# A change to a kernel

A Trainium2 kernel in raw Bass for eight cores. Each change is traced through the code before it is run; then its result is given, and at the end why.

## The inputs

From the reference program:

~~~python
D_MODEL = 1024
BATCH = 1
SEQ = 1024
DEPTH = 1
CHUNK = 64
PLE_DIM = 256
EPS = 1e-6
A_HEADS = 8
A_HEAD_DIM = 64
A_WIDTH = A_HEADS * A_HEAD_DIM
A_LOOKBACK = 8
A_BAND = A_LOOKBACK + 1
REL_CLIP = 128
N_REL = 2 * REL_CLIP + 1
B_HEADS = 4
B_KEY_DIM = 128
B_VAL_DIM = 128
B_QK_WIDTH = B_HEADS * B_KEY_DIM
B_V_WIDTH = B_HEADS * B_VAL_DIM
CONV_WIDTH = 4
B_CONV_CH = 2 * B_QK_WIDTH + B_V_WIDTH
D_FF = ((8 * D_MODEL // 3 + 255) // 256) * 256
N_BRANCH = 2
SPLIT_A = 3 * A_WIDTH
SPLIT_CONV = SPLIT_A + B_CONV_CH
SPLIT_Z = SPLIT_CONV + B_V_WIDTH
SPLIT_BETA = SPLIT_Z + B_HEADS
SPLIT_DECAY = SPLIT_BETA + B_HEADS
D_IN = SPLIT_DECAY + N_BRANCH * D_MODEL
kernel_name = "hybrid_chunked_attn_gated_deltanet_block"
_drawn_inputs = setup_inputs
def setup_inputs(seed: int = 0) -> dict:
    key = jax.random.key(seed)
    ks = jax.random.split(key, 24)
    f32 = jnp.float32
    def nrm(k, shape, scale):
        return jax.random.normal(k, shape, f32) * scale
    def gain(k, shape):
        return 1.0 + 0.1 * jax.random.normal(k, shape, f32)
    x = jax.random.normal(ks[0], (BATCH, SEQ, D_MODEL), f32)
    p = jax.random.normal(ks[1], (DEPTH, BATCH, SEQ, PLE_DIM), f32)
    g_mix = gain(ks[2], (DEPTH, D_MODEL))
    w_in = nrm(ks[3], (DEPTH, D_MODEL, D_IN), D_MODEL ** -0.5)
    conv_w = nrm(ks[4], (DEPTH, CONV_WIDTH, B_CONV_CH), CONV_WIDTH ** -0.5)
    a_log = jnp.log(jax.random.uniform(ks[5], (DEPTH, B_HEADS), f32, 1.0, 16.0))
    dt = jnp.exp(jax.random.uniform(ks[6], (DEPTH, B_HEADS), f32,
                                    np.log(1e-3), np.log(1e-1)))
    dt_bias = dt + jnp.log(-jnp.expm1(-dt))
    rel_bias = nrm(ks[7], (DEPTH, A_HEADS, N_REL), 0.1)
    w_onorm = gain(ks[8], (DEPTH, B_VAL_DIM))
    w_branch_a = nrm(ks[9], (DEPTH, A_WIDTH, D_MODEL), A_WIDTH ** -0.5)
    w_branch_b = nrm(ks[10], (DEPTH, B_V_WIDTH, D_MODEL), B_V_WIDTH ** -0.5)
    w_out = nrm(ks[11], (DEPTH, D_MODEL, D_MODEL), D_MODEL ** -0.5)
    g_ffn = gain(ks[12], (DEPTH, D_MODEL))
    w_gate_up = nrm(ks[13], (DEPTH, D_MODEL, 2 * D_FF), D_MODEL ** -0.5)
    w_down = nrm(ks[14], (DEPTH, D_FF, D_MODEL), D_FF ** -0.5)
    g_ple = gain(ks[15], (DEPTH, D_MODEL))
    w_ple_gate = nrm(ks[16], (DEPTH, D_MODEL, D_MODEL), D_MODEL ** -0.5)
    w_ple_proj = nrm(ks[17], (DEPTH, PLE_DIM, D_MODEL), PLE_DIM ** -0.5)
    g_final = gain(ks[18], (D_MODEL,))
    return {"x": x, "p": p, "g_mix": g_mix, "w_in": w_in, "conv_w": conv_w,
            "a_log": a_log, "dt_bias": dt_bias, "rel_bias": rel_bias, "w_onorm": w_onorm,
            "w_branch_a": w_branch_a, "w_branch_b": w_branch_b, "w_out": w_out,
            "g_ffn": g_ffn, "w_gate_up": w_gate_up, "w_down": w_down,
            "g_ple": g_ple, "w_ple_gate": w_ple_gate, "w_ple_proj": w_ple_proj,
            "g_final": g_final}
def setup_inputs(seed=0):
    import zlib
    import numpy as np
    out = dict(_drawn_inputs(seed))
    spreads = {}
    factors = {'rel_bias': 8.0, 'g_ple': 3.601}
    for name, (base, spread) in spreads.items():
        noise = np.random.default_rng([zlib.crc32(name.encode()), seed]).standard_normal(out[name].shape)
        drawn = base * np.exp(spread * noise) if base else spread * noise
        out[name] = __import__('jax').numpy.asarray(drawn.astype(out[name].dtype))
    for name, factor in factors.items():
        out[name] = (out[name] * factor).astype(out[name].dtype)
    return out
~~~

## The kernel

This version passes the check below. Parts that the changes do not touch are left out, as marked.

~~~python
import numpy as np
import concourse.bass as bass
from concourse import mybir
from contextlib import ExitStack
CORES, P, D = 8, 128, 1024
S = 1024
KT = D // P
HALF = KT // 2
TILES = S // P
OWN = S - P
A_HEADS, A_DIM, LOOKBACK, REL_CLIP, CHUNK = 8, 64, 8, 128, 64
PAIRS = A_HEADS // 2
WINDOW = 5 * P
OLD = S - WINDOW
HALFW = WINDOW // 2
VALUE_TILES = WINDOW // P
BANK = 512
B_HEADS, B_DIM, CONV = 4, 128, 4
FEATS = 2 * B_HEADS
Q_COLS = P + 4
SUB = 32
ROUNDS = TILES // 2
MATS = TILES * B_HEADS
D_FF = 2816
GROUP = 256
GROUPS = D_FF // GROUP
EPS = 1e-6
NEG = -1e30
C_IDENT, C_ONES, C_CUM, C_MASK, C_ONORM, C_FOLD = 0, P, 2 * P, 3 * P, 4 * P, 5 * P
N_CONST = C_FOLD + 8
P_GMIX, P_CONV = 0, KT
P_ALOG = P_CONV + 12 * CONV
P_DTB = P_ALOG + B_HEADS
P_EPS = P_DTB + B_HEADS
P_G8 = P_EPS + 4
N_PARAM = P_G8 + 8 * KT
THIRDS = ((0, OLD), (OLD, OLD + HALFW), (OLD + HALFW, S))
class Job:
    def __init__(self, kind, pieces, tokens=None, feature=None):
        self.kind, self.pieces, self.tokens, self.feature = kind, pieces, tokens, feature
        self.width = BANK if tokens is None else tokens[1] - tokens[0]
OWN_ORDER = (("conv_q", 0), ("key", 0), ("conv_q", 1), ("key", 1), ("query", 0), ("conv_q", 2), ("key", 2), ("query", 1),
# ... lines 43 to 45 left out
    def held(kind, feature, spans):
        nonlocal n
        for span in spans:
            jobs.append(Job(kind, [(n, k, k) for k in range(KT)], span, feature))
        n += 1
# ... lines 51 to 66 left out
JOBS, N_EARLY = early_jobs()
Z_JOB = next(j for j, job in enumerate(JOBS) if job.kind == "z")
FIRST_MID = JOBS[Z_JOB].pieces[0][0]
def late_jobs(first):
    jobs, order, n = {}, [], first
    def stream(name, start, end):
        nonlocal n
        jobs.setdefault(name, Job("tokens", [])).pieces.extend((n + (k - start) // 2, k % 2, k) for k in range(start, end))
        order.append((name, start, end))
        n += (end - start) // 2
    def halves(names):
        for part in range(2):
            for name in names:
                stream(name, part * HALF, (part + 1) * HALF)
# ... lines 81 to 96 left out
LATE, LATE_ORDER, N_BLOCKS = late_jobs(N_EARLY)
FIRST_LATE = LATE[("out", 0)].pieces[0][0]
N_WIDE = FIRST_MID
JOB_MARK, BLOCK_MARK, MARKED = {}, {}, set()
_count = 0
VALUE_JOBS = [j for j, job in enumerate(JOBS) if job.kind == "value"]
# ... lines 103 to 106 left out
def job_of(name):
    return LATE[name] if isinstance(name, tuple) else JOBS[name]
# ... lines 109 to 119 left out
EARLY_RAW, WIDE_RAW, EARLY_W, MID_W, LATE_W = 2, 1 + TILES, 3, 4, 5
OLD_W = EARLY_W + MID_W + LATE_W
FIRST_OLD = 2 * B_HEADS
RAW = EARLY_RAW + WIDE_RAW
MORE_AT = tuple(FIRST_LATE + n for n in (4,5,6,9,10,16))
RAW_SLOT = [n % EARLY_RAW if n < N_WIDE else (n - N_WIDE + EARLY_RAW) % RAW for n in range(MORE_AT[0])]
# ... lines 126 to 129 left out
def raw_slot(n):
    return RAW_SLOT[n]
def w_slot(n):
    if n < FIRST_OLD:
        return n % EARLY_W
    if n < FIRST_MID:
        return (2, 0, OLD_W, 1)[(n - FIRST_OLD) % (EARLY_W + 1)]
    if n < FIRST_LATE:
        turn = (n - FIRST_MID) % (MID_W + EARLY_W)
        return EARLY_W + turn if turn < MID_W else (turn - MID_W + 2) % EARLY_W
    turn = (n - FIRST_LATE) % (EARLY_W + LATE_W)
    if turn < LATE_W:
        return EARLY_W + MID_W + turn
    return (w_slot(FIRST_LATE - EARLY_W) + turn - LATE_W) % EARLY_W
def before(slot_of, n):
    users = [m for m in range(n) if slot_of(m) == slot_of(n)]
    return (users[-1] if users else None), len(users)
def weights_before(n):
    last = before(w_slot, n)[0]
    if w_slot(n) == OLD_W and last is None:
        return FIRST_OLD - 1
    if last is None and n >= FIRST_LATE:
        s = w_slot(n) - EARLY_W - MID_W
        return max(m for m in range(FIRST_LATE) if w_slot(m) - EARLY_W in (max(s - 1, 0), min(s, MID_W - 1)))
    if last is None and n >= FIRST_MID:
        return max(job.pieces[-1][0] for job in JOBS if job.kind in ("key", "value"))
    return last
RAW_BEFORE = [before(raw_slot, n) for n in range(N_BLOCKS)]
W_BEFORE = [weights_before(n) for n in range(N_BLOCKS)]
LAST_OLD = max(j for j, job in enumerate(JOBS) if job.tokens is not None and job.tokens[0] < OLD)
FIRST_IN_OLD = next(n for n in range(N_BLOCKS) if w_slot(n) == OLD_W)
def mark_before(n):
    return JOB_MARK[LAST_OLD] if n == FIRST_IN_OLD else BLOCK_MARK[W_BEFORE[n]]
def makeable(b):
    n = 0
    while n + 1 < N_BLOCKS and (W_BEFORE[n + 1] is None or W_BEFORE[n + 1] <= b):
        n += 1
    return n
FIRST_JOBS = 3
ATTENTION_SLOTS = A_HEADS + 2
# ... lines 170 to 187 left out
PIECES = steps_of_pieces()
ATTENTION0 = len(PIECES) - ATTENTION_SLOTS
ENDED = [[j for j, i in pieces if i == KT - 1] for pieces in PIECES]
_begun = [max((JOBS[j].pieces[i][0] for j, i in pieces), default=0) for pieces in PIECES]
BEGUN = [max(_begun[:n + 1]) for n in range(len(PIECES))]
CONV_JOBS = [j for j, job in enumerate(JOBS) if job.kind == "conv"]
LAST_THIRD = {JOBS[j].feature: n for n, j in enumerate(CONV_JOBS) if JOBS[j].tokens[1] == S}
CONV_FEATURES = [JOBS[j].feature for j, job in enumerate(JOBS)
                 if job.kind == "conv_q" or job.kind == "conv" and job.tokens[1] == S]
def bank_number(j):
    if j <= VALUE_JOBS[-1]:
        return (0, 4, 1, 5, 6)[JOBS[j].feature] if j in VALUE_JOBS else j % 4
    return (j - VALUE_JOBS[-1] - 1) % 2
ON_BANK_BEFORE = [max((m for m in range(j) if bank_number(m) == bank_number(j)), default=None) for j in range(len(JOBS))]
EMPTIED_BY_ACT = [job.kind in ("value", "z", "gate") for job in JOBS]
EMPTIED = [sum(1 for m in range(j + 1) if EMPTIED_BY_ACT[m] == EMPTIED_BY_ACT[j]) for j in range(len(JOBS))]
def end_of(j):
    return next((n for n, js in enumerate(ENDED) if j in js), -1)
HEAD_STEPS = (4, 6, 9, 12)
INVERSE0 = 15
SOLVES_AT = {15: 1, 16: 3, 17: 3, 18: 3, 19: 3, 20: 3, 21: 3, 22: 3, 23: 3, 24: 3, 25: 2}
TAPS_AT = {2: 31, 3: 37}
SILUS_AT = (24, 24, 39, 40)
# ... lines 211 to 214 left out
    def put(step, name, n=0):
        at.setdefault(step, []).append((name, n))
# ... lines 217 to 277 left out
STAGES = stages()
SILU_ORDER = []
# ... lines 280 to 282 left out
SILUS_OF_V = max(SILU_ORDER.index(f) for f in range(B_HEADS)) + 1
def count_before(name, step, place):
    return sum(1 for n in range(step + 1) for at, (what, _) in enumerate(STAGES[n])
               if what == name and (n < step or at < place))
WIDE_STEP = ATTENTION0 - 7
WEIGHTS_BY = []
# ... lines 289 to 294 left out
def weights_by(step):
    return WEIGHTS_BY[step] if step >= 0 else EARLY_W - 1
def raw_order():
    def freed(n):
        if n < N_WIDE:
            return next(s for s in range(len(PIECES)) if weights_by(s - 1) >= n - EARLY_RAW)
        t = n - N_WIDE - 1
        return LEVELS0 + 8 if t < 0 else RECURSION0 + 3 * t + (0 if t else 2)
    first = N_WIDE + WIDE_RAW
    return sorted(range(EARLY_RAW, first), key=lambda n: (freed(n), n)) + list(range(first, N_BLOCKS))
RAW_ORDER = raw_order()
def hybrid_block(nc, x_t, x_own, p_t, blocks, consts_d, params_d, gains_d, bias_d, out_d, gc_rows):
    f32, f32r = mybir.dt.float32, mybir.dt.float32r
    ALU, ACT, AX = mybir.AluOpType, mybir.ActivationFunctionType, mybir.AxisListType
    ctx = ExitStack()
    with ctx:
        BASE, K = 16512, 1024
        PAD = CONV - 1
        def at(name, shape, dt, offset):
            return nc.alloc_sbuf_tensor_at(name, shape, dt, offset=BASE + int(offset) + (64 if offset >= 104 * K else 0))
# ... lines 315 to 318 left out
        SQUARES_BY_DVE = (2, 5)
        SQUARE_SUMS = ((0, 1, 2), (2, 3, 3), (0, 2, 3), (4, 5, 4), (6, 7, 6))
# ... lines 321 to 331 left out
        qb = at("qb", [P, B_HEADS, P], f32, 20 * K)
        gcb = [at(f"gcb{n}", [P, TILES, P], f32, (114 + 4 * n) * K) for n in range(2)]
        dec7 = at("dec7", [P, B_HEADS, P], f32, 122 * K)
        squared = at("squared", [P, TILES, P], f32, 124 * K)
# ... lines 336 to 338 left out
        Y = at("Y", [P, SUB, SUB], f32, 118 * K)
# ... lines 340 to 342 left out
        ROUND = 2 * B_HEADS
# ... lines 344 to 346 left out
        def four(name, offset):
            return at(name, [P, B_HEADS, P], f32, offset * K)
# ... lines 349 to 359 left out
        mT = [at(f"mT{n}", [P, KT, P], f32r, (108 + 4 * n) * K) for n in range(2)]
        x_res = at("x_res", [P, D], f32, 18 * K)
        prod = [at(f"prod{n}", [P, BANK], f32, (96 + 2 * n) * K) for n in range(2)]
        merged = at("merged", [P, D], f32, 118 * K)
        out_sb = at("out_sb", [P, D], f32, 118 * K)
        hT = [at(f"hT{n}", [P, KT, P], f32r, (96 + 4 * n) * K) for n in range(2)]
        junk = at("junk", [P, D], f32, 104 * K)
        gains = [at(f"gain{n}", [P, D], f32, o * K) for n, o in enumerate((144, 0, 4))]
        xg = at("xg", [P, D], f32, 140 * K)
        sig = [at(f"sig{n}", [P, BANK], f32, (144 + 2 * n) * K) for n in range(2)]
        hidT = [[at(f"hidT{g}{n}", [P, 2, P], f32r, (148 + 2 * g + n) * K) for n in range(2)] for g in range(2)]
        hid = [at(f"hid{n}", [P, GROUP], f32, (156 + n) * K) for n in range(2)]
        sil = [at(f"sil{n}", [P, GROUP], f32, (158 + n) * K) for n in range(2)]
        p_raw = at("p_raw", [P, 2, P], f32, 160 * K)
        pT_ple = [at(f"pT_ple{n}", [P, 2, P], f32r, (161 + n) * K) for n in range(2)]
        consts = at("consts", [P, N_CONST], f32, 164 * K)
        off = [164 * K + 4 * N_CONST]
        def tiny(name, n):
            off[0] += (n * 4 + 31) // 32 * 32
            return at(name, [P, n], f32, off[0] - (n * 4 + 31) // 32 * 32)
        params = tiny("params", N_PARAM)
        gates8 = tiny("gates8", TILES * 8)
        (sp_a, sp_b, beta, g_log, neg_gc, gam, ngam, kds, g_end, gdiff, gc_sb, lb, c_b, c_w, c_k, ss, ln_ss, rk, rinv
         ) = (tiny(n, MATS) for n in
              "sp_a sp_b beta g_log neg_gc gam ngam kds g_end gdiff gc_sb lb c_b c_w c_k ss ln_ss rk rinv".split())
        rate, ssq, ln_q, rq, gam_q, sso, ln_o, ro = (tiny(n, 4) for n in "rate ssq ln_q rq gam_q sso ln_o ro".split())
        nmax, row_sum, r_sum = tiny("nmax", 2), tiny("row_sum", 4), tiny("r_sum", 2)
        rstd_tok, neg_own = tiny("rstd_tok", 40), tiny("neg_own", 8)
        ssx, ss_eps, ln_x, rstd_x = tiny("ssx", 8), tiny("ss_eps", 4), tiny("ln_x", 4), tiny("rstd_x", 4)
        assert off[0] <= 171 * K
        raw = [at(f"raw{s}", [P, 1024], f32, (171 + 4 * s) * K) for s in range(EARLY_RAW)]
        raw += [at(f"raw{EARLY_RAW + s}", [P, 1024], f32, (60 + 4 * s if s else 203) * K) for s in range(WIDE_RAW)]
        raw += [at(f"raw{RAW + s}", [P, 1024], f32, o * K) for s, o in enumerate((128, 132, 136, 8, 12, 124))]
        w_early = [[at(f"w{s}_{n}", [P, 1024], f32r, (179 + 8 * s + 4 * n) * K) for n in range(2)] for s in range(EARLY_W)]
        w_old = [at(f"wo{n}", [P, 1024], f32r, 4 * n * K) for n in range(2)]
        w_late = [[at(f"wl{s}_{n}", [P, 1024], f32r, (24 + 20 * n + 4 * s) * K) for n in range(2)] for s in range(LATE_W)]
        def w_part(n, a):
            s = w_slot(n)
            if s < EARLY_W:
                return w_early[s][a][:, :]
            if s < EARLY_W + MID_W:
                s -= EARLY_W
                return h_new[:, a, 2 * s:2 * s + 2, 0:BANK]
            if s == OLD_W:
                return w_old[a][:, :]
            return w_late[s - EARLY_W - MID_W][a][:, :]
        def w_columns(n, a, part):
            w = w_part(n, a)
            return w[:, part, :] if EARLY_W <= w_slot(n) < EARLY_W + MID_W else w[:, part * BANK:(part + 1) * BANK]
        def raw_block(n):
            r = raw[raw_slot(n)][:, :]
            return r.rearrange("p (k n) -> p k n", k=2) if EARLY_W <= w_slot(n) < EARLY_W + MID_W else r
        ident = consts[:, C_IDENT:C_IDENT + P]
        ones = consts[:, C_ONES:C_ONES + P]
        cum = consts[:, C_CUM:C_CUM + P]
        decay_mask = consts[:, C_MASK:C_MASK + P]
        onorm = consts[:, C_ONORM:C_ONORM + P]
        fold = consts[0:16, C_FOLD:C_FOLD + 8]
        eps_col = params[:, P_EPS:P_EPS + 1]
        acc2 = ctx.enter_context(nc.psum_tensor("acc2", [P, 2 * BANK], f32))
        pair_a = ctx.enter_context(nc.psum_tensor("pair_a", [P, 2 * BANK], f32))
        one2 = ctx.enter_context(nc.psum_tensor("one2", [P, 2 * BANK], f32))
        pair_b = ctx.enter_context(nc.psum_tensor("pair_b", [P, 2 * BANK], f32))
        acc = [acc2[:, n * BANK:(n + 1) * BANK] for n in range(2)]
        one = [one2[:, n * BANK:(n + 1) * BANK] for n in range(2)]
        banks = [*acc, pair_a[:, 0:BANK], pair_a[:, BANK:2 * BANK], *one, pair_b[:, BANK:2 * BANK]]
        def by_head(bank):
            return bank.rearrange("p (h i) -> p h i", i=P)
        def blocks_of(bank, n):
            return bank.rearrange("p (m i) -> p m i", i=n)
        tok_ps, kk_ps = by_head(one2[:, :]), by_head(pair_b[:, :])
        turn_ps, state_ps = by_head(one[0]), by_head(one[1])
        kq_ps, q_ps = by_head(pair_b[:, 0:BANK]), by_head(pair_b[:, BANK:2 * BANK])
        n32_ps = [blocks_of(pair_a[:, n * BANK:n * BANK + BANK // 2], SUB) for n in range(2)]
        u32_ps = [blocks_of(pair_a[:, n * BANK + BANK // 2:(n + 1) * BANK], SUB) for n in range(2)]
        n64_ps = u64_ps = blocks_of(pair_b[:, 0:BANK], 64)
        def sem(name):
            return ctx.enter_context(nc.semaphore(name))
        def sems(names):
            return [sem(n) for n in names.split()]
        params_loaded, consts_loaded, own_loaded, p_loaded, out_stored = sems(
            "params_loaded consts_loaded own_loaded p_loaded out_stored")
        x_loaded = [sem(f"x_loaded{k}") for k in range(KT)]
        raw_loaded = [sem(f"raw_loaded{s}") for s in range(RAW + len(MORE_AT))]
        mask_loaded = [sem(f"mask_loaded{s}") for s in range(2)]
        gain_loaded = [sem(f"gain_loaded{n}") for n in range(3)]
        gcb_loaded = [sem(f"gcb_loaded{s}") for s in range(2)]
        bias_loaded = [sem(f"bias_loaded{n}") for n in range(A_HEADS // 2)]
        gc_stored = sem("gc_stored")
        hi_made, lo_made, multiplied, emptied_dve, emptied_act = sems(
            "hi_made lo_made multiplied emptied_dve emptied_act")
        h_hi_made, h_lo_made, sq_act, sq_added, sum_ready, rstd_made, rows_made, cols_ready, cols_read = sems(
            "h_hi_made h_lo_made sq_act sq_added sum_ready rstd_made rows_made cols_ready cols_read")
        wg_zeroed, wg_hi, wg_made, g8_ready = sems("wg_zeroed wg_hi wg_made g8_ready")
        rate_made, decay_in, decay_ln, g_made, gc_ready, gc_read, gct_ready, gct_made, gc_done, gdiff_made = sems(
            "rate_made decay_in decay_ln g_made gc_ready gc_read gct_ready gct_made gc_done gdiff_made")
        tap_made, conv_made, silu_made = sems("tap_made conv_made silu_made")
        tok_ready, kk_ready, squares_made, ss_made, r_made, cb_made, dec_made, kdec_made, aT_made, diag_made, ck_made = sems(
            "tok_ready kk_ready squares_made ss_made r_made cb_made dec_made kdec_made aT_made diag_made ck_made")
        tt_made, inv_made, spread_made, spread_pool, t64_made, n32_ready, ns32_made, u32_ready, t32_made, n64_ready, ns64_made, u64_ready, tt_final = sems(
            "tt_made inv_made spread_made spread_pool t64_made n32_ready ns32_made u32_ready t32_made n64_ready ns64_made u64_ready tt_final")
        v_ready, vtok_made, ks_ready, R_made, tr_ready, w_made, ds_ready, kept_made, state_made = sems(
            "v_ready vtok_made ks_ready R_made tr_ready w_made ds_ready kept_made state_made")
        kq_ready, q_made, pT_made, qs_ready, oq_made, gamq_made, o_made, o_inv_made, o_normed, yb_made = sems(
            "kq_ready q_made pT_made qs_ready oq_made gamq_made o_made o_inv_made o_normed yb_made")
        sc_ready, sc_read, max_made, pr_made, prT_ready, prT_made, oa_ready, ya_made = sems(
            "sc_ready sc_read max_made pr_made prT_ready prT_made oa_ready ya_made")
        yT_ready, yT_hi, yT_lo, merged_made, mT_ready, mT_hi, mT_lo = sems(
            "yT_ready yT_hi yT_lo merged_made mT_ready mT_hi mT_lo")
        x_made, x_sq, xg_made, hT_ready, hT_hi, hT_lo, rstdx_made = sems(
            "x_made x_sq xg_made hT_ready hT_hi hT_lo rstdx_made")
        sil_made, hid_made, hidT_ready, hidT_hi, hidT_lo, p_hi, p_lo, sig_made, out_act, out_dve, merge_read, gate_made, z_made, quarter_ready = sems(
            "sil_made hid_made hidT_ready hidT_hi hidT_lo p_hi p_lo sig_made out_act out_dve merge_read gate_made z_made quarter_ready")
        def lo_wait(eng, n):
            eng.wait_ge(lo_made, n + 1)
        def make_hi(act, n):
            act.wait_ge(raw_loaded[raw_slot(n)], 16 * (RAW_BEFORE[n][1] + 1))
            if W_BEFORE[n] is not None:
                act.wait_ge(multiplied, mark_before(n))
            nc.scalar.activation(w_part(n, 0), raw_block(n), ACT.Copy).then_inc(hi_made, 1)
        def make_lo(dve, n):
            dve.wait_ge(hi_made, n + 1)
            nc.vector.tensor_tensor(w_part(n, 1), raw_block(n), w_part(n, 0).bitcast(f32), ALU.subtract).then_inc(lo_made, 1)
        class Ahead:
            def __init__(self, make):
                self.make, self.next = make, 0
            def to(self, last):
                while self.next <= min(last, N_BLOCKS - 1):
                    self.make(self.next)
                    self.next += 1
        def bank_of(j):
            return banks[bank_number(j)]
        def job_done(eng, name):
            eng.wait_ge(multiplied, JOB_MARK[name])
        def emptied(eng, j):
            eng.wait_ge(emptied_act if EMPTIED_BY_ACT[j] else emptied_dve, EMPTIED[j])
        def last_block(name, end=None):
            return LATE[name].pieces[-1 if end is None else end - 1][0]
        def lead(g):
            return (2, 2, 1)[g] if g < 3 else 4
        def tile_of(t):
            return slice(t * P, (t + 1) * P)
        def window(tokens):
            return slice(tokens[0] - OLD, tokens[1] - OLD)
        def half_of(c):
            return slice(c * BANK, (c + 1) * BANK)
        def col(a, t, h):
            return a[:, t * B_HEADS + h:t * B_HEADS + h + 1]
        def cols(a, t):
            return a[:, t * B_HEADS:(t + 1) * B_HEADS].unsqueeze(2).to_broadcast([P, B_HEADS, P])
        def of_head(a, h):
            return a[:, :].rearrange("p (t h) -> p h t", h=B_HEADS)[:, h, :]
        def mats(r):
            return slice(ROUND * r, ROUND * (r + 1))
        def quarter(n):
            return slice(SUB * n, SUB * (n + 1))
        def tap(f, w):
            return params[:, P_CONV + CONV * f + w:P_CONV + CONV * f + w + 1]
        def moved(buf, s):
            return buf[:, PAD - s:PAD - s + S].rearrange("p (t i) -> p t i", i=P)
        LOWER, UPPER = slice(0, 64), slice(64, P)
        block = ctx.enter_context(nc.Block())
        @block.sync
        def _(sp):
            sp.dma_start(params[:, :], params_d).then_inc(params_loaded, 16)
            sp.dma_start(raw[0][:, :], blocks[0]).then_inc(raw_loaded[0], 16)
            for k in range(KT):
                sp.dma_start(x_sb[:, k, :], x_t[k]).then_inc(x_loaded[k], 16)
            sp.dma_start(raw[1][:, :], blocks[1]).then_inc(raw_loaded[1], 16)
            sp.dma_start(consts[:, :], consts_d).then_inc(consts_loaded, 16)
            for n in RAW_ORDER:
                last = RAW_BEFORE[n][0]
                if n in MORE_AT:
                    s = MORE_AT.index(n)
                    if s == 5:
                        sp.wait_ge(yT_ready, 2)
                    else:
                        sp.wait_ge(sc_read, (4, 4, 5, A_HEADS, A_HEADS)[s])
                elif last is None:
                    t = n - N_WIDE - 1
                    if t < 0:
                        sp.wait_ge(spread_made, 1)
                        sp.wait_ge(spread_pool, ROUNDS - 1)
                    elif t == 0:
                        sp.wait_ge(tr_ready, 1)
                    else:
                        sp.wait_ge(R_made, t)
                    if t == TILES - 1:
                        sp.wait_ge(kq_ready, 1)
                else:
                    lo_wait(sp, last)
                sp.dma_start(raw[raw_slot(n)][:, :], blocks[n]).then_inc(raw_loaded[raw_slot(n)], 16)
            for c, made in ((0, out_act), (1, out_dve)):
                sp.wait_ge(made, 1)
                sp.dma_start(out_d[:, half_of(c)], out_sb[:, half_of(c)]).then_inc(out_stored, 16)
            sp.wait_ge(out_stored, 32)
        @block.gpsimd
        def _(pool):
            g = nc.gpsimd
            masks = consts_d[:, C_MASK:C_MASK + P].unsqueeze(1).to_broadcast([P, TILES, P])
            def load_gc(h):
                src = gc_rows.rearrange("(t h) i -> h t i", h=B_HEADS)[h].unsqueeze(0).to_broadcast([P, TILES, P])
                pool.dma_start(gcb[h % 2][:, :, :], masks).then_inc(mask_loaded[h % 2], 16)
                pool.wait_ge(mask_loaded[h % 2], 16 * (h // 2 + 1))
                pool.dma_start(gcb[h % 2][:, :, :], src, accum_op=ALU.add).then_inc(gcb_loaded[h % 2], 16)
            for step in range(ATTENTION0):
                for name, n in STAGES[step]:
                    if name == "gc":
                        pool.wait_ge(gc_stored, 16)
                        pool.wait_ge(consts_loaded, 16)
                        load_gc(0)
                        load_gc(1)
                    if name == "diag" and n < B_HEADS - 1:
                        pool.wait_ge(aT_made, n + 1)
                        if n + 2 < B_HEADS:
                            load_gc(n + 2)
                        for q in range(4):
                            g.tensor_copy(Lc[quarter(q), n::B_HEADS, :], aT_all[quarter(q), n::B_HEADS, quarter(q)])
                        pool.drain().then_inc(diag_made, 1)
                    if name == "spread":
                        if n == 0:
                            pool.wait_ge(tt_made, 1)
                            for T in T64:
                                g.memset(T[quarter(0), :, quarter(1)], 0.0)
                            pool.drain()
                        if n == 0:
                            pool.wait_ge(inv_made, 1)
                        else:
                            for q in range(4):
                                g.tensor_scalar(aT_all[quarter(q), mats(n), quarter(q)], TTc[quarter(q), mats(n), :], -1.0,
                                                None, ALU.mult)
                            pool.drain().then_inc(spread_pool, 1)
                        if n >= 2:
                            pool.wait_ge(n64_ready, n - 1)
                        g.tensor_copy(T64[n % 2][quarter(0), :, quarter(0)], Tc[quarter(0), mats(n), :])
                        g.tensor_copy(T64[n % 2][quarter(1), :, quarter(1)], Tc[quarter(1), mats(n), :])
                        pool.drain().then_inc(t64_made, 1)
        @block.scalar
        def _(act):
            A = nc.scalar.activation
            loaded = [None]
            def table(name):
                if loaded[0] != name:
                    nc.scalar.preload_act_table_set(name)
                    loaded[0] = name
            def log_exp():
                table("natural_log_exp_and_others")
            ahead = Ahead(lambda n: make_hi(act, n))
            def square_sums(src, scratch, sums):
                for h in range(B_HEADS):
                    A(scratch[:, h, :], src[:, h, :], ACT.Square, accum_out=sums[:, h:h + 1])
                act.drain()
            log_exp()
            act.wait_ge(params_loaded, 16)
            A(rate[:, :], params[:, P_ALOG:P_ALOG + B_HEADS], ACT.Exp).then_inc(rate_made, 1)
            act.wait_ge(wg_zeroed, 1)
            A(wg[:, :, 0:8], params[:, P_G8:].rearrange("p (k c) -> p k c", c=8), ACT.Copy).then_inc(wg_hi, 1)
            def square(k):
                A(sq[k][:, :], x_sb[:, k, :], ACT.Square).then_inc(sq_act, 1)
            ahead.to(0)
            for k in range(KT):
                act.wait_ge(x_loaded[k], 16)
                gain = params[:, P_GMIX + k:P_GMIX + k + 1]
                A(h_old[0][:, k, :], x_sb[:, k, 0:OLD], ACT.Copy, scale=gain).then_inc(h_hi_made, 1)
                A(h_new[:, 0, k, :], x_sb[:, k, OLD:S], ACT.Copy, scale=gain).then_inc(h_hi_made, 1)
                if k not in SQUARES_BY_DVE:
                    square(k)
            ahead.to(EARLY_W - 1)
            act.wait_ge(sum_ready, 1)
            A(rstd[:, :], pair_b[:, :], ACT.Ln, bias=eps_col, scale=1.0 / D)
            act.drain()
            A(rstd[:, :], rstd[:, :], ACT.Exp, scale=-0.5).then_inc(rstd_made, 1)
            def silu(f):
                act.wait_ge(conv_made, CONV_FEATURES.index(f) + 1)
                table("silu_and_others")
                dst = kvb[:, :, f, :] if f < FEATS else qb[:, f - FEATS, :]
                A(dst, dst, ACT.Silu).then_inc(silu_made, 1)
            def empty(j):
                job_done(act, j)
                c = JOBS[j].feature
                if JOBS[j].kind == "value":
                    A(va_tok[:, c, :], bank_of(j), ACT.Copy, scale=rstd_tok[:, 8 * c:8 * c + 1]).then_inc(emptied_act, 1)
                elif c == 0:
                    log_exp()
                    A(z_sb[:, :], bank_of(j), ACT.Copy, scale=rstd_tok[:, 32:33])
                    A(z_unit[:, :], bank_of(j), ACT.Exp, scale=neg_own[:, 0:1]).then_inc(emptied_act, 1)
                else:
                    A(gate_sb[:, half_of(c - 1)], bank_of(j), ACT.Copy, scale=rstd_tok[:, 32:33]
                      ).then_inc(emptied_act, 1)
            def ended_before(step):
                if step:
                    return ENDED[step - 1]
                return range(FIRST_JOBS)
            for step in range(ATTENTION0):
                for j in ended_before(step):
                    if j in VALUE_JOBS[:3]:
                        empty(j)
                for name, n in STAGES[step]:
                    if name == "tap":
                        emptied(act, CONV_JOBS[LAST_THIRD[n] - 1])
                        A(kvb[:, 0:5, n, :], moved(convin[n % 2], 0)[:, 0:5, :], ACT.Copy, scale=tap(n, CONV - 1)
                          ).then_inc(tap_made, 1)
                    if name == "tap_end":
                        emptied(act, CONV_JOBS[LAST_THIRD[n]])
                        A(kvb[:, 5:, n, :], moved(convin[n % 2], 0)[:, 5:, :], ACT.Copy, scale=tap(n, CONV - 1)
                          ).then_inc(tap_made, 1)
                    if name == "silu":
                        silu(n)
                    if name == "decay":
                        log_exp()
                        act.wait_ge(decay_in, 1)
                        both = gates8[:, :].rearrange("p (t c) -> p t c", c=8)
                        A(sp_a[:, :].rearrange("p (t c) -> p t c", c=4), both[:, :, 0:4], ACT.Exp, scale=-1.0)
                        A(sp_b[:, :].rearrange("p (t c) -> p t c", c=4), both[:, :, 4:8], ACT.Exp, scale=-1.0)
                        act.drain()
                        A(lb[:, :], sp_a[:, :], ACT.Ln, bias=1.0)
                        A(sp_b[:, :], sp_b[:, :], ACT.Ln, bias=1.0).then_inc(decay_ln, 1)
                    if name == "cum":
                        log_exp()
                        act.wait_ge(gc_ready, 1)
                        A(gc_sb[:, :], one[1][:, 0:MATS], ACT.Copy).then_inc(gc_read, 1)
                        A(neg_gc[:, :], one[1][:, 0:MATS], ACT.Copy, scale=-1.0)
                        A(gam[:, :], one[1][:, 0:MATS], ACT.Exp).then_inc(gc_read, 1)
                        A(g_end[:, :], one[1][:, MATS:2 * MATS], ACT.Exp).then_inc(gc_read, 1)
                    if name == "gc":
                        act.wait_ge(gct_ready, 1)
                        A(gc_t[:, :], pair_b[0:MATS, 0:P], ACT.Copy).then_inc(gct_made, 1)
                        act.wait_ge(gct_made, 1)
                        act.dma_start(gc_rows, gc_t[:, :]).then_inc(gc_stored, 16)
                        log_exp()
                        act.wait_ge(gdiff_made, 1)
                        A(kds[:, :], gdiff[:, :], ACT.Exp).then_inc(gc_done, 1)
                    if name == "tok":
                        act.wait_ge(tok_ready, n + 1)
                        A(squared[:, :, :], tok_ps, ACT.Square).then_inc(squares_made, 1)
                    if name == "norm":
                        log_exp()
                        act.wait_ge(ss_made, n + 1)
                        A(of_head(ln_ss, n), of_head(ss, n), ACT.Ln, bias=eps_col)
                        act.drain()
                        A(of_head(rk, n), of_head(ln_ss, n), ACT.Exp, scale=-0.5)
                        A(of_head(rinv, n), of_head(ln_ss, n), ACT.Exp, scale=0.5).then_inc(r_made, 1)
                    if name == "prep":
                        log_exp()
                        act.wait_ge(gcb_loaded[n % 2], 16 * (n // 2 + 1))
                        act.wait_ge(cb_made, n + 1)
                        own = TILES - 1
                        A(dec7[:, n, :], gcb[n % 2][:, own, :], ACT.Exp, bias=col(neg_gc, own, n))
                        for t in range(TILES):
                            last = A(gcb[n % 2][:, t, :], gcb[n % 2][:, t, :], ACT.Exp, bias=col(c_b, t, n))
                        last.then_inc(dec_made, 1)
                    if name == "spread" and n == 0:
                        act.wait_ge(tt_made, 1)
                        for q in range(4):
                            last = A(aT_all[quarter(q), mats(n), quarter(q)], TTc[quarter(q), mats(n), :], ACT.Copy, scale=-1.0)
                        last.then_inc(spread_made, 1)
                    if name == "diag" and n == B_HEADS - 1:
                        act.wait_ge(aT_made, B_HEADS)
                        for q in range(4):
                            last = A(Lc[quarter(q), n::B_HEADS, :], aT_all[quarter(q), n::B_HEADS, quarter(q)], ACT.Copy)
                        last.then_inc(diag_made, 1)
                        act.wait_ge(ck_made, 1)
                        for t in range(TILES):
                            last = A(kdec_all[:, n, t, :], tok_ps[:, t, :], ACT.Copy, scale=col(c_k, t, n))
                        last.then_inc(kdec_made, 1)
                    if name == "n32":
                        act.wait_ge(n32_ready, n + 1)
                        A(Ns32[quarter(1), :, :], n32_ps[0][quarter(1), :, :], ACT.Copy)
                        A(Ns32[quarter(3), :, :], n32_ps[1][quarter(3), :, :], ACT.Copy).then_inc(ns32_made, 1)
                    if name == "u32":
                        act.wait_ge(u32_ready, n + 1)
                        A(aT_all[quarter(0), mats(n), quarter(1)], u32_ps[0][quarter(0), :, :], ACT.Copy)
                        A(T64[n % 2][quarter(1), :, quarter(0)], u32_ps[0][quarter(1), :, :], ACT.Copy, scale=-1.0)
                        A(aT_all[quarter(2), mats(n), quarter(3)], u32_ps[1][quarter(2), :, :], ACT.Copy
                          ).then_inc(t32_made, 1)
                    if name == "n64":
                        act.wait_ge(n64_ready, n + 1)
                        A(Ns64[UPPER, :, :], n64_ps[UPPER, :, :], ACT.Copy).then_inc(ns64_made, 1)
                    if name == "u64":
                        act.wait_ge(u64_ready, n + 1)
                        A(aT_all[LOWER, mats(n), UPPER], u64_ps[LOWER, :, :], ACT.Copy).then_inc(tt_final, 1)
                    if name == "vtok":
                        act.wait_ge(v_ready, n + 1)
                        for h in range(B_HEADS):
                            last = A(kvb[:, n, h, :], turn_ps[:, h, :], ACT.Copy, scale=col(rinv, n, h))
                        last.then_inc(vtok_made, 1)
                    if name == "tr" and 1 <= n < TILES - 1:
                        act.wait_ge(state_made, n)
                        for h in range(B_HEADS):
                            last = A(kept[:, h, :], state[:, h, :], ACT.Copy, scale=col(g_end, n, h))
                        last.then_inc(kept_made, 1)
                    if name == "kq":
                        act.wait_ge(kq_ready, 1)
                        log_exp()
                        square_sums(q_ps, oq, ssq)
                        A(ln_q[:, :], ssq[:, :], ACT.Ln, bias=eps_col)
                        act.drain()
                        A(rq[:, :], ln_q[:, :], ACT.Exp, scale=-0.5).then_inc(q_made, 1)
                    if name == "qs":
                        act.wait_ge(qs_ready, 1)
                        act.wait_ge(gamq_made, 1)
                        for h in range(B_HEADS):
                            last = A(oq[:, h, :], kq_ps[:, h, :], ACT.Copy, scale=gam_q[:, h:h + 1])
                        last.then_inc(oq_made, 1)
                    if name == "bias":
                        act.wait_ge(tr_ready, (3, 5, TILES, TILES)[n])
                        if n == A_HEADS // 2 - 1:
                            act.wait_ge(ds_ready, TILES - 1)
                        two = slice(2 * n, 2 * n + 2)
                        act.dma_start(bias[:, two, :], bias_d[:, two, :]).then_inc(bias_loaded[n], 16)
                    if name == "osum":
                        act.wait_ge(o_made, 1)
                        log_exp()
                        square_sums(o_sb, oq, sso)
                        A(ln_o[:, :], sso[:, :], ACT.Ln, bias=eps_col, scale=1.0 / B_DIM)
                        act.drain()
                        A(ro[:, :], ln_o[:, :], ACT.Exp, scale=-0.5).then_inc(o_inv_made, 1)
                ahead.to(weights_by(step))
                for j in ended_before(step - 1) if step else ():
                    if JOBS[j].kind == "conv_q":
# ... lines 780 to 823 left out
            def round_half(dst, c, src, ready, count, made):
                act.wait_ge(ready, count)
                A(dst[:, 4 * c:4 * c + 4, :], by_head(src), ACT.Copy).then_inc(made, 1)
# ... lines 827 to 833 left out
            def squares(n, c):
                log_exp()
                act.wait_ge(x_made, 2 * n + c + 1)
                A(junk[:, half_of(c)], x_res[:, half_of(c)], ACT.Square, accum_out=ssx[:, 2 * n + c:2 * n + c + 1])
                act.drain()
                if c == 0:
                    A(ss_eps[:, n:n + 1], ssx[:, 2 * n:2 * n + 1], ACT.Identity, bias=eps_col, scale=1.0 / D)
                    act.drain()
            def own_rstd(n):
                A(ln_x[:, n:n + 1], ssx[:, 2 * n + 1:2 * n + 2], ACT.Ln, bias=ss_eps[:, n:n + 1], scale=1.0 / D)
                act.drain()
                A(rstd_x[:, n:n + 1], ln_x[:, n:n + 1], ACT.Exp, scale=-0.5).then_inc(rstdx_made, 1)
# ... lines 846 to 883 left out
            def quarter_of(q):
                return slice(BANK + q * GROUP, BANK + (q + 1) * GROUP)
# ... lines 886 to 911 left out
        def _(dve):
            V = nc.vector
# ... lines 914 to 921 left out
            def add_squares(n):
                a, b, by_act = SQUARE_SUMS[n]
                dve.drain()
                dve.wait_ge(sq_act, by_act)
                TTs(sq[a][:, :], sq[a][:, :], sq[b][:, :], ALU.add).then_inc(sq_added, 1)
# ... lines 927 to 940 left out
            def taps(buf, f):
                dst = kvb[:, :, f, :]
                dve.drain()
                dve.wait_ge(tap_made, 2 * (LAST_THIRD[f] // 3) + 2)
                for s in range(1, CONV):
                    if s > 1:
                        dve.drain()
                    last = STT(dst, moved(buf, s), tap(f, CONV - 1 - s), dst, ALU.mult, ALU.add)
                return last
            def taps_of_query(dst, src, f):
                dve.drain()
                last = TS(dst, src[:, Q_COLS - P:], tap(f, CONV - 1), None, ALU.mult)
                for s in range(1, CONV):
                    dve.drain()
                    last = STT(dst, src[:, Q_COLS - P - s:Q_COLS - s], tap(f, CONV - 1 - s), dst, ALU.mult, ALU.add)
                return last
# ... lines 957 to 978 left out
            def finish_query(j):
                f = JOBS[j].feature
                dve.drain()
                TTs(cq[:, :], cq[:, :], rstd[:, S - Q_COLS:S], ALU.mult)
                taps_of_query(qb[:, f - FEATS, :], cq[:, :], f).then_inc(conv_made, 1)
            dve.wait_ge(rstd_made, 1)
            for buf in convin:
                V.memset(buf[:, 0:PAD], 0.0)
# ... lines 987 to 991 left out
            def biased(h):
                dve.wait_ge(sc_ready, h + 1)
                dve.wait_ge(bias_loaded[h // 2], 16)
                if h >= 2:
                    dve.wait_ge(pr_made, h - 1)
                STT(sc[h % 2][:, :], pair_a[:, 0:WINDOW], A_DIM ** -0.5, bias[:, h, :], ALU.mult, ALU.add
                    ).then_inc(sc_read, 1)
                dve.drain()
                V.tensor_reduce(nmax[:, h % 2:h % 2 + 1], sc[h % 2][:, :], AX.X, ALU.max, negate=True).then_inc(max_made, 1)
# ... lines 1001 to 1003 left out
            for step in range(ATTENTION0):
                if step < RECURSION0:
                    ahead.to(weights_by(step - 1))
                for name, n in STAGES[step]:
# ... lines 1008 to 1052 left out
                    if name == "prep":
                        dve.wait_ge(dec_made, n + 1)
                        dve.wait_ge(kk_ready, n + 1)
                        TTs(aT_all[:, n::B_HEADS, :], kk_ps, gcb[n % 2][:, :, :], ALU.mult).then_inc(aT_made, 1)
                    if name == "inv":
                        dve.wait_ge(diag_made, B_HEADS)
# ... lines 1059 to 1121 left out
            def gated_b(c):
                job_done(dve, ("branch_b", c))
                dve.wait_ge(gate_made, c + 1)
                TTs(prod[c][:, :], acc[c][:, :], gate_sb[:, half_of(2 + c)], ALU.mult).then_inc(merge_read, 1)
# ... lines 1126 to 1149 left out
            def lo_half(dst, c, src, rounded, count, made):
                dve.wait_ge(rounded, count)
                TTs(dst[1][:, 4 * c:4 * c + 4, :], by_head(src), dst[0][:, 4 * c:4 * c + 4, :].bitcast(f32),
                    ALU.subtract).then_inc(made, 1)
# ... lines 1154 to 1168 left out
            def residual(c, src, gain):
                TTs(x_res[:, half_of(c)], x_res[:, half_of(c)], src, ALU.add).then_inc(x_made, 1)
                if gain is not None:
                    dve.drain()
                    TTs(xg[:, half_of(c)], x_res[:, half_of(c)], gains[gain][:, half_of(c)], ALU.mult
                        ).then_inc(xg_made, 1)
# ... lines 1175 to 1215 left out
            def add_gated(cols_of, gate, made):
                dve.wait_ge(sig_made, made)
                job_done(dve, ("proj", 0 if made == 1 else 1))
                TTs(gate, gate, pair_a[:, cols_of], ALU.mult)
                dve.drain()
                TTs(x_res[:, cols_of], x_res[:, cols_of], gate, ALU.add).then_inc(x_made, 1)
# ... lines 1222 to 1234 left out
        def _(pe):
            mm, tr = nc.tensor.matmul, nc.tensor.transpose
            PASSES = ((0, 0), (0, 1), (1, 0))
            def marked(last, name, i):
                if (name, i) in MARKED:
                    last.then_inc(multiplied, 1)
            FIRST_LO = PASSES[1:]
# ... lines 1242 to 1271 left out
            def gates(k, a):
                first, end = k + a == 0, k == KT - 1 and a == 1
                mm(one2[:, 0:OLD], wg[:, k, :], h_old[a][:, k, :], start=first, stop=False)
                mm(one2[:, OLD:BANK], wg[:, k, :], h_new[:, a, k, 0:BANK - OLD], start=False, stop=end)
                return mm(one2[:, BANK:S], wg[:, k, :], h_new[:, a, k, BANK - OLD:], start=first, stop=end)
# ... lines 1277 to 1297 left out
            def heads(out, left, right, ready):
                for h in range(B_HEADS):
                    last = mm(out[:, h, :], left(h), right(h), start=True, stop=True)
                last.then_inc(ready, 1)
            def key(t):
                return lambda h: kvb[:, t, B_HEADS + h, :]
            last_query = max(j for j, job in enumerate(JOBS) if job.kind == "query")
            def scores(h):
                if h == 0:
                    emptied(pe, last_query)
                    pe.wait_ge(tt_final, ROUNDS)
                else:
                    pe.wait_ge(sc_read, h)
                rows = slice(A_DIM * (h % 2), A_DIM * (h % 2 + 1))
                for a, e in ((0, BANK), (BANK, WINDOW)):
                    last = mm(pair_a[:, a:e], qa[rows, h // 2, :], ka[rows, h // 2, a:e], start=True, stop=True)
                last.then_inc(sc_ready, 1)
            for step in range(ATTENTION0):
                for place, (name, n) in enumerate(STAGES[step]):
                    if name == "cols":
                        pe.wait_ge(consts_loaded, 16)
                        pe.wait_ge(rows_made, 1)
                        for t in range(TILES):
# ... lines 1321 to 1436 left out
            def stream(name, x, out, start=0, end=None, begins=True, ends=True):
                pieces = LATE[name].pieces
                for i in range(len(pieces))[start:end]:
                    n, part, k = pieces[i]
                    if i == start or pieces[i - 1][0] != n:
                        lo_wait(pe, n)
                    for a, b in PASSES:
                        last = mm(out, x[a][:, k, :], w_columns(n, b, part), start=(begins and i == 0 and a + b == 0),
                                  stop=(ends and i == len(pieces) - 1 and a == 1))
                    marked(last, name, i)
            def turn_half(out, src, ready):
                for n in range(4):
                    last = tr(out[:, tile_of(n)], src[:, tile_of(n)], ident)
                last.then_inc(ready, 1)
# ... lines 1451 to 1514 left out
            def turn_hidden(v):
                pe.wait_ge(hid_made, v + 1)
                if v >= 2:
                    pe.wait_ge(hidT_lo, v - 1)
                for n in range(2):
                    last = tr(one[v % 2][:, tile_of(n)], hid[v % 2][:, tile_of(n)], ident)
                last.then_inc(hidT_ready, 1)
# ... lines 1522 to 1544 left out
            def ple_quarter(q, start, end):
                for i in range(start, end):
                    n, part, k = pieces[i]
                    if q == 0 and part == 0:
                        lo_wait(pe, n)
                    w = [w_columns(n, b, part)[:, q * GROUP:(q + 1) * GROUP] for b in range(2)]
                    for a, b in PASSES:
                        last = mm(quarters[q], hT[a][:, k, :], w[b], start=(i == 0 and a + b == 0),
                                  stop=(i == KT - 1 and a == 1))
                    if q == 1:
                        marked(last, ("ple", 1), i)
                return last
# ... lines 1557 to 1564 left out
def constants():
    c = np.zeros((P, N_CONST), np.float32)
    j, i = np.arange(P)[:, None], np.arange(P)[None, :]
    c[:, C_IDENT:C_IDENT + P] = j == i
    c[:, C_ONES:C_ONES + P] = 1.0
    c[:, C_CUM:C_CUM + P] = j <= i
    c[:, C_MASK:C_MASK + P] = np.where(j <= i, 0.0, NEG)
    c[:, C_FOLD:] = (j < 16) & (j % 8 == i[:, :8])
    return c
def held(w):
    k, n = w.shape[0] // P, w.shape[1] // P
    return w.reshape(k, P, n, P).transpose(2, 1, 0, 3).reshape(n, P, k * P)
def streamed(w):
    k, n = w.shape[0] // (2 * P), w.shape[1] // BANK
    return w.reshape(k, 2, P, n, BANK).transpose(3, 0, 2, 1, 4).reshape(n, k, P, 2 * BANK)
def kernel(**inputs):
# ... lines 1581 to 1634 left out
    aps = [nc.dram_tensor(n, v.shape, mybir.dt.float32, kind="ExternalInput").ap() for n, v in maps[0].items()]
    aps.append(nc.dram_tensor("out", (P, D), mybir.dt.float32, kind="ExternalOutput").ap())
    aps.append(nc.dram_tensor("gc_rows", (TILES * B_HEADS, P), mybir.dt.float32, kind="Internal").ap())
# ... lines 1638 to 1641 left out
~~~

## The check

Each version is built for the chip and then run in the instruction-level simulator with its race detector on. The run must end, and the outputs must be finite and agree with the reference within bounds. A version can fail by a data race, a semaphore race, a deadlock, NaN or inf, wrong values, a read of memory that it has not written, or a refusal by the build. The simulator fills memory that was never written with NaN and refuses most reads of bytes that still belong to an earlier tile.

## Change 1, to the kernel above

~~~diff
--- before.py
+++ after.py
@@ -557,25 +557,30 @@
         def _(pool):
             g = nc.gpsimd
             masks = consts_d[:, C_MASK:C_MASK + P].unsqueeze(1).to_broadcast([P, TILES, P])
-            def load_gc(h):
+            def load_mask(h):
+                pool.dma_start(gcb[h % 2][:, :, :], masks).then_inc(mask_loaded[h % 2], 16)
+            def add_gc(h):
                 src = gc_rows.rearrange("(t h) i -> h t i", h=B_HEADS)[h].unsqueeze(0).to_broadcast([P, TILES, P])
-                pool.dma_start(gcb[h % 2][:, :, :], masks).then_inc(mask_loaded[h % 2], 16)
                 pool.wait_ge(mask_loaded[h % 2], 16 * (h // 2 + 1))
                 pool.dma_start(gcb[h % 2][:, :, :], src, accum_op=ALU.add).then_inc(gcb_loaded[h % 2], 16)
             for step in range(ATTENTION0):
                 for name, n in STAGES[step]:
                     if name == "gc":
+                        pool.wait_ge(rstd_made, 1)
+                        load_mask(0)
+                        load_mask(1)
                         pool.wait_ge(gc_stored, 16)
-                        pool.wait_ge(consts_loaded, 16)
-                        load_gc(0)
-                        load_gc(1)
+                        add_gc(0)
+                        add_gc(1)
                     if name == "diag" and n < B_HEADS - 1:
                         pool.wait_ge(aT_made, n + 1)
                         if n + 2 < B_HEADS:
-                            load_gc(n + 2)
+                            load_mask(n + 2)
                         for q in range(4):
                             g.tensor_copy(Lc[quarter(q), n::B_HEADS, :], aT_all[quarter(q), n::B_HEADS, quarter(q)])
                         pool.drain().then_inc(diag_made, 1)
+                        if n + 2 < B_HEADS:
+                            add_gc(n + 2)
                     if name == "spread":
                         if n == 0:
                             pool.wait_ge(tt_made, 1)
~~~

### Trace

1. The hunks, in order.
   - `load_gc(h)` is split into `load_mask(h)`, a DMA of the mask into `gcb[h % 2]` incrementing `mask_loaded[h % 2]`, and `add_gc(h)`, a wait on that semaphore and the accumulating DMA from `gc_rows` incrementing `gcb_loaded[h % 2]`.
   - In stage "gc", `pool.wait_ge(rstd_made, 1)` and two mask loads now precede `gc_stored`; the wait on `consts_loaded` is removed; the two adds follow.
   - In stage "diag", `load_mask(n + 2)` stays before the copies into `Lc`, and `add_gc(n + 2)` moves after the drain that increments `diag_made`.
   - No shape, PSUM bank or other engine's code changes.

2. Source of the mask. Does the removed `consts_loaded` wait leave unwritten bytes to be read? `masks` is built from `consts_d[:, C_MASK:C_MASK + P]`, the external input in DRAM. The SBUF tensor `consts` is not an operand of this DMA. The other Pool operations printed are copies of `aT_all` and `Tc`, a multiplication of `TTc` by -1, and memsets; none reads `consts`. The input-tensor source closes this.

3. Source of the sum. `gc_rows` is an internal DRAM tensor written by `act.dma_start(gc_rows, gc_t[:, :]).then_inc(gc_stored, 16)`. Both `add_gc(0)` and `add_gc(1)` come after `pool.wait_ge(gc_stored, 16)` on the Pool queue. The value 16 is the full count of that one DMA. For h = 2 and h = 3 the same wait has already been passed. No read of `gc_rows` has moved ahead of its write.

4. Mask against sum on one buffer. Could an accumulate read the destination before the mask lands?
   - h = 0: mask on `mask_loaded[0]` to 16; `add_gc(0)` waits 16 * (0 // 2 + 1) = 16.
   - h = 1: mask on `mask_loaded[1]` to 16; the wait is 16.
   - h = 2: `mask_loaded[0]` rises from 16 to 32; the wait is 32.
   - h = 3: `mask_loaded[1]` rises to 32; the wait is 32.

   The Trainium skill's page "DMA: Bandwidth & Descriptors" says that queue order does not order a DMA that reads what an earlier one wrote, and that the full semaphore count does. Each accumulate waits for that count. Can two increments mix on one semaphore? The mask for h = 2 is issued only after `add_gc(0)` waited for 16, so two DMAs are never in flight on `mask_loaded[0]`; index 1 follows the same pattern.

5. Reuse of `gcb` in "diag". At n = 0 Pool waits `aT_made` >= 1, then issues the mask for h = 2 into `gcb[0]`. The readers of head 0 are ACT, whose `dec7` activation and eight in-place exponentials precede `dec_made`, and DVE, whose multiply waits `dec_made` and increments `aT_made`. The wait therefore covers ACT's accesses and DVE's read. At n = 1 the wait is 2 and the buffer is `gcb[1]`. At n = 2, `n + 2 < B_HEADS` is 4 < 4, false, so nothing is loaded or added. The mask position is unchanged here.

6. The later add. Can `prep` use a buffer that holds only the mask? For n = 2 ACT waits `gcb_loaded[0]` >= 16 * 2 = 32, incremented only by `add_gc(0)` and `add_gc(2)`. For n = 3 it waits `gcb_loaded[1]` >= 32. The accumulation semaphore, not the mask semaphore, gates the exponentials, so delay alone cannot expose the mask.

7. Cycles. At n = 0 Pool passes `aT_made` >= 1, copies, drains, increments `diag_made`, then waits `mask_loaded[0]` >= 32 and issues the add. The mask DMA is already issued and needs no further consumer. Head 2's preparation needs the add, but the add does not need head 2. At n = 1, `aT_made` >= 2 needs head 1, whose buffer was filled by `add_gc(1)` in stage "gc". At n = 2, `aT_made` >= 3 needs `gcb_loaded[0]` = 32, issued after diag 0. `pool.drain()` now stands before `add_gc`, but the increment is still after the copies. No cycle appears.

8. The new first wait. `rstd_made` is incremented once, on `A(rstd[:, :], rstd[:, :], ACT.Exp, scale=-0.5)`. ACT reaches it in its prologue after `sum_ready`; nothing printed before it waits on Pool. A wait for 1 on a semaphore with one increment is satisfiable and unambiguous.

9. The bytes under the early masks. `at("gcb{n}", ..., (114 + 4 * n) * K)` gives offsets 114K to 118K and 118K to 122K, 4096 bytes each; offsets of 104K and above carry the same 64-byte shift. Formerly any earlier tenant had until `gc_stored`; now it has only until `rstd_made`. Printed tenants are:
   - `Y` at 118K, used by the inverse stages; `inv` begins with `dve.wait_ge(diag_made, B_HEADS)`, and the fourth increment follows all heads' `aT_made`.
   - `mT` from 108K to 116K, `merged` and `out_sb` at 118K, all tail buffers for merging and output.
   - `dec7` at 122K begins where `gcb[1]` ends, and `squared` starts at 124K.

   None of these is live between `rstd_made` and `gc_stored`.

10. Tenants from the front. Could `x_sb`, `sq` or the gate rows lie there? Their allocations are among omitted lines, as are DVE's `rows_made` producer and part of PE's reads. What the wait orders can be set down. ACT's reads of every `x_sb[:, k, :]` and its squares precede the `rstd` activations, and `sum_ready` follows the PE sum over the squares. A square buffer whose last reader is that sum is covered. A DVE reader of `x_sb` for the low half, or a row scratch made from `rstd` afterwards, is covered only if PE's unseen order or its address covers it. The printed lines name no such tenant at 114K to 122K; the omitted addresses leave a residual risk, not a finding.

11. Neighbours and legality. A GpSimd DMA may accumulate, and the skill assigns accumulation to SWDGE. Both DMAs keep their former operands and one shared destination shape `[P, TILES, P]`. Pool's copies can now run between the mask's issue and the add: they write `Lc` and read `aT_all`. `Lc`'s address is omitted, but the old code also issued both DMAs before these copies without waiting for the accumulate, so the set of concurrent writes is not enlarged there.

12. Weighing. The sequence, counts, buffer reuse and queue progress all close on quoted waits. The riskiest new access is the write of the first two masks into 114K to 122K directly after `rstd_made`; for square buffers it is closed by `act.wait_ge(sum_ready, 1)` before `rstd_made`, while other early tenants cannot be excluded from omitted lines. The forecast is a pass, with a data race on an early scratch as the leading alternative.

Verdict before the run: it passes the check (chance of passing: 66 in 100).

### Result

The version passed the check. It also gave the right result on a Trainium2 chip.

## Why change 1 passed

A near version failed with a data race:

~~~text
RaceCondition: Single-core race (core 0)
WRITE(sq4_57) without proper synchronization with prior op WRITE(gcb0_74) that updates mask_loaded0 to 16, but this WRITE only waited on mask_loaded0 >= 0. The prior op is SDMA packets on SWDGE queue 0 (qPoolDynamic) engines 0,1,2,3,4,5,6,7,8,9,10,11,12,13,14,15 (#0 on engine 0).
Prior Instruction I-505 :  PL DMACopy out=[dt.float32@gcb0_74_set:[[1024, 128], [128, 8], [1, 128]]] in=[dt.float32@consts_set+384:[[648, 128], [0, 8], [1, 128]]] queue=qPoolDynamic mode=Copy oob_is_err=True cce_op=AluOpType.bypass single_packet=False ant_dge_precooked=False  update:S[mask_loaded0]+=16
[cut]
~~~

From that version to this one:

~~~diff
--- before.py
+++ after.py
@@ -567,4 +567,5 @@
                 for name, n in STAGES[step]:
                     if name == "gc":
+                        pool.wait_ge(rstd_made, 1)
                         load_mask(0)
                         load_mask(1)
~~~

The easiest break is the early mask load. The mask no longer waits for `gc_stored`, so it can reach `gcb[0]` and `gcb[1]` while the front of the kernel still uses those bytes. The line that keeps it right is `pool.wait_ge(rstd_made, 1)`. ACT increments `rstd_made` only after its own squares and `act.wait_ge(sum_ready, 1)`. The sum behind `sum_ready` needs the squares, DVE's additions into them included; its PE lines are left out.

The near version lacks only that wait. Its message pairs `WRITE(sq4_57)` with the earlier Pool DMA write of `gcb0_74` that brings `mask_loaded0` to 16. So a square buffer shares bytes with `gcb[0]`, although the addresses of `sq` are left out. `sq[4]` is written by ACT's `square(k)` and by DVE's `add_squares`; the message does not say which write it caught. In the kernel before the change, `pool.wait_ge(gc_stored, 16)` stood in front of both DMAs and protected these bytes.

The rest holds by the code. The accumulate waits `16 * (h // 2 + 1)` on `mask_loaded`, the full count that the skill's DMA page asks for before a dependent DMA. The later masks still follow `aT_made`, and `prep` waits on `gcb_loaded`. The removed `consts_loaded` wait guarded no read of the mask DMA, whose source is `consts_d` in DRAM.

The trace in hindsight. The forecast was right. Step 10 decided it: it asked whether `sq` lies under the early masks and closed that through `sum_ready` before `rstd_made`, which step 12 names as the riskiest access. Step 10 rested on left-out lines, the addresses of `x_sb` and `sq` and the PE sum, and said so; step 11 noted that the address of `Lc` is left out. The near version's message settles that `sq4` overlaps `gcb0`. The pass settles, for the simulator, the doubt about other early tenants at 114K to 122K: no race with them was reported. The chip run gave the right result, but one right run does not by itself show that order.

To carry over. When a DMA into a reused SBUF region is moved ahead of the wait that used to precede it, check that the new first wait follows the last access of every earlier tenant of those bytes, here the square buffer `sq[4]` that the message shows under `gcb[0]`.
